# A change to a kernel

A Trainium2 kernel in raw Bass. Each change is traced through the code before it is run; then its result is given, and at the end why.

## The inputs

From the reference program:

~~~python
D_MODEL = 1024
BATCH = 1
SEQ = 1024
DEPTH = 1
SB_HEADS = 16
SB_HEAD_DIM = 64
SB_WIDTH = SB_HEADS * SB_HEAD_DIM
SB_BLOCK = 128
GLA_HEADS = 4
GLA_KEY_WIDTH = D_MODEL // 2
GLA_VALUE_WIDTH = D_MODEL
GLA_DK = GLA_KEY_WIDTH // GLA_HEADS
GLA_DV = GLA_VALUE_WIDTH // GLA_HEADS
GLA_GATE_RANK = 16
GLA_GATE_TAU = 16.0
GLA_CHUNK = 64
D_FF = -(-8 * D_MODEL // (3 * 256)) * 256
RMS_EPS = 1e-6
IN_SIZES = (SB_WIDTH, SB_WIDTH, SB_WIDTH,
            GLA_KEY_WIDTH, GLA_KEY_WIDTH, GLA_VALUE_WIDTH, GLA_VALUE_WIDTH, GLA_GATE_RANK,
            D_MODEL, D_MODEL)
IN_WIDTH = sum(IN_SIZES)
kernel_name = "hybrid_stickbreak_gla_gated_block"
_drawn_inputs = setup_inputs
def setup_inputs(seed: int = 0) -> dict:
    key = jax.random.key(seed)
    ks = jax.random.split(key, 16)
    f32 = jnp.float32
    nrm = lambda k, shape, fan_in: jax.random.normal(k, shape, f32) * (fan_in ** -0.5)
    gain = lambda k, shape: 1.0 + 0.02 * jax.random.normal(k, shape, f32)
    return {
        "x": jax.random.normal(ks[0], (BATCH, SEQ, D_MODEL), f32),
        "norm1_g": gain(ks[1], (DEPTH, D_MODEL)),
        "w_in": nrm(ks[2], (DEPTH, D_MODEL, IN_WIDTH), D_MODEL),
        "sb_q_norm_g": gain(ks[3], (DEPTH, SB_HEAD_DIM)),
        "sb_k_norm_g": gain(ks[4], (DEPTH, SB_HEAD_DIM)),
        "gla_gate_w2": nrm(ks[5], (DEPTH, GLA_GATE_RANK, GLA_KEY_WIDTH), GLA_GATE_RANK),
        "gla_gate_b": 0.1 * jax.random.normal(ks[6], (DEPTH, GLA_KEY_WIDTH), f32),
        "gla_out_norm_g": gain(ks[7], (DEPTH, GLA_DV)),
        "w_branch_sb": nrm(ks[8], (DEPTH, SB_WIDTH, D_MODEL), SB_WIDTH),
        "w_branch_gla": nrm(ks[9], (DEPTH, GLA_VALUE_WIDTH, D_MODEL), GLA_VALUE_WIDTH),
        "w_out": nrm(ks[10], (DEPTH, D_MODEL, D_MODEL), D_MODEL),
        "norm2_g": gain(ks[11], (DEPTH, D_MODEL)),
        "w_ffn_gate": nrm(ks[12], (DEPTH, D_MODEL, D_FF), D_MODEL),
        "w_ffn_up": nrm(ks[13], (DEPTH, D_MODEL, D_FF), D_MODEL),
        "w_ffn_down": nrm(ks[14], (DEPTH, D_FF, D_MODEL), D_FF),
    }
def setup_inputs(seed=0):
    import zlib
    import numpy as np
    out = dict(_drawn_inputs(seed))
    spreads = {}
    factors = {'norm1_g': 3.243,
     'sb_q_norm_g': 22.578,
     'sb_k_norm_g': 29.11,
     'gla_gate_b': 3.792,
     'gla_out_norm_g': 8.0,
     'norm2_g': 11.349}
    for name, (base, spread) in spreads.items():
        noise = np.random.default_rng([zlib.crc32(name.encode()), seed]).standard_normal(out[name].shape)
        drawn = base * np.exp(spread * noise) if base else spread * noise
        out[name] = __import__('jax').numpy.asarray(drawn.astype(out[name].dtype))
    for name, factor in factors.items():
        out[name] = (out[name] * factor).astype(out[name].dtype)
    return out
~~~

## The kernel

This version passes the check below. Parts that the changes do not touch are left out, as marked.

~~~python
from contextlib import ExitStack
import numpy as np
import concourse.bass as bass
from concourse import mybir
F32 = mybir.dt.float32
F32R = mybir.dt.float32r
I32 = mybir.dt.int32
BF16 = mybir.dt.bfloat16
ALU = mybir.AluOpType
ACT = mybir.ActivationFunctionType
AX_X = mybir.AxisListType.X
ds = bass.ds
P = 128
S = 1024
D = 1024
KT = D // P
TT = S // P
HALF = 512
NH = S // HALF
EPS = 1e-6
SB_HEADS, SB_DH = 16, 64
# ... lines 22 to 26 left out
TAU = 16.0
# ... lines 28 to 31 left out
def need(eng, sem, value):
    if isinstance(value, int) and value <= 0:
        return
    eng.wait_ge(sem, value)
class Chain:
    def __init__(self, eng, sem):
        self.eng, self.sem, self.base, self.n = eng, sem, 0, 0
# ... lines 39 to 48 left out
class Weights:
    def __init__(self, nc, ctx, name, ring):
        self.nc, self.ring, self.base = nc, ring, 0
        sb = lambda n, dt: ctx.enter_context(nc.sbuf_tensor(f"{name}_{n}", [P, ring, D], dt))
        sem = lambda n: ctx.enter_context(nc.semaphore(f"{name}_{n}"))
        self.ones = ctx.enter_context(nc.sbuf_tensor(f"{name}_ones", [P, 64], F32))
# ... lines 55 to 58 left out
    def prime_pool(self, pool):
        self.nc.gpsimd.memset(self.ones[:], 1.0).then_inc(self.rounded, 1)
        pool.wait_ge(self.rounded, 1)
        pool.sem_inc(self.ready, self.ring)
# ... lines 63 to 72 left out
    def split(self, pool, lot, step, done=None):
# ... lines 74 to 79 left out
        self.nc.gpsimd.tensor_scalar(hi[:, 64:D], raw[:, 64:D], 1.0, 0.0, ALU.mult, ALU.add).then_inc(self.rounded, 1)
        pool.wait_ge(self.rounded, self.base + lot + step + 2)
        for at in (slice(0, D // 2), slice(D // 2, D)):
# ... lines 83 to 90 left out
def project_part(nc, acc, wt, xt, half, part, parts):
    (w_hi, w_lo), (x_hi, x_lo) = wt, xt
    steps = [(a, b, k) for a, b in ((w_hi, x_hi), (w_hi, x_lo), (w_lo, x_hi)) for k in range(KT)]
    per = len(steps) // parts
    ins = None
    for n in range(part * per, (part + 1) * per):
        a, b, k = steps[n]
        ins = nc.tensor.matmul(acc, a[:, k, :], b[:, k, half * HALF:(half + 1) * HALF],
                               start=(n == 0), stop=(n == len(steps) - 1))
    return ins
def constants(nc, ctx):
    sb = lambda n, shape, dt: ctx.enter_context(nc.sbuf_tensor(n, shape, dt))
    c = {
        "ident": sb("ident", [P, P], F32), "ident_b": sb("ident_b", [P, P], BF16),
# ... lines 105 to 128 left out
    for _ in range(3):
        rsqrt_newton(nc, chain, ms, y, u)
def norm_transposed(nc, c, name, src, x, g_all, ssq, gain, hT, W, following):
# ... lines 132 to 135 left out
    with ExitStack() as ctx:
        sb = lambda n, shape, dt=F32: ctx.enter_context(nc.sbuf_tensor(f"{name}_{n}", shape, dt))
        sem = lambda n: ctx.enter_context(nc.semaphore(f"{name}_{n}"))
# ... lines 139 to 141 left out
        bank = [ctx.enter_context(nc.psum_tensor(f"{name}_t{i}", [P, 4, P], F32)) for i in range(BANKS)]
# ... lines 143 to 147 left out
        t_done = sem("t_done")
# ... lines 149 to 153 left out
        with nc.Block() as block:
            @block.sync
            def _(sp):
# ... lines 157 to 163 left out
            def _(act):
# ... lines 165 to 170 left out
                def high(i):
                    for half in range(2):
                        act.wait_ge(t_done, 2 * i + half + 1)
                        nc.scalar.copy(block_of(h_hi, i, half), bank[(2 * i + half) % BANKS][:]).then_inc(hi_done, 1)
# ... lines 175 to 184 left out
            def _(pool):
# ... lines 186 to 190 left out
            def _(dve):
                chain = Chain(dve, dve_step)
                dve.sem_inc(lo_done, BANKS)
# ... lines 194 to 199 left out
                def scale(i):
# ... lines 201 to 204 left out
                def low(i):
                    for half in range(2):
                        dve.wait_ge(hi_done, 2 * i + half + 1)
                        nc.vector.tensor_tensor(block_of(h_lo, i, half), bank[(2 * i + half) % BANKS][:],
                                                block_of(h_hi, i, half), ALU.subtract).then_inc(lo_done, 1)
# ... lines 210 to 218 left out
            def _(pe):
                pe.wait_ge(const_made, CONSTANTS)
                for i in range(TT):
                    pe.wait_ge(xg_ready, i + 1)
                    for half in range(2):
# ... lines 224 to 227 left out
                            ins = nc.tensor.transpose(bank[u][:, q, :], xg[:, i, k * P:(k + 1) * P], c["ident"][:])
                        ins.then_inc(t_done, 1)
SLOTS = 32
SCORE_SLOT = [0, 1, 2, 3, 4, 5, 6, 7, 9, 11, 12, 13, 14, 15, 16, 17]
SCORE_STEPS = [(hh, tb) for hh in range(2) for tb in range(TT)]
WEIGHT_STEPS = [(hh, g, j) for hh in range(2) for g in range(NH) for j in range(4 * g + 4)]
WEIGHT_SLOT = list(range(6, 10)) + list(range(11, 31))
NSC, NWT = len(SCORE_STEPS), len(WEIGHT_STEPS)
# ... lines 236 to 247 left out
BRANCH_SLOT = 22
BRANCH_TILES = 6
BRANCH_RING = 3
# ... lines 251 to 257 stand in the diff
        ps = lambda n, shape: ctx.enter_context(nc.psum_tensor(f"sb_{n}", shape, F32))
        sem = lambda n: ctx.enter_context(nc.semaphore(f"sb_{n}"))
        qs = [sb(f"qs{e}", [P, S], F32R) for e in range(2)]
        kh = [sb(f"kh{e}", [P, S], F32R) for e in range(2)]
        kl = [sb(f"kl{e}", [P, S], F32R) for e in range(2)]
        k_new = sb("k_new", [P, S], F32)
        q_st = sb("q_st", [P, 2, S], F32R)
        k_st = sb("k_st", [P, 2, S], F32R)
        sq = sb("sq", [P, NH, HALF], F32)
        gains = sb("gains", [P, 2], F32)
        ms = sb("ms", [P, 2, TT * 2], F32)
# ... lines 269 to 279 stand in the diff
        o_low = sb("o_low", [SB_DH, HALF], F32)
        og = sb("og", [P, BRANCH_RING, S], F32)
        G = [ps(f"g{h}", [P, HALF]) for h in range(NH)]
        Z = [z0, ps("z1", [P, S])]
        T = ps("t", [P, HALF])
        O = ps("o", [P, HALF])
        g_loaded, gains_made = sem("g_loaded"), sem("gains_made")
        g_done = [sem(f"g_done{h}") for h in range(NH)]
        g_free = [sem(f"g_free{h}") for h in range(NH)]
        sq_ready = sem("sq_ready")
        k_rs_ready = sem("k_rs_ready")
        q_scale_ready = sem("q_scale_ready")
        q_high, k_high = sem("q_high"), sem("k_high")
        split_done = sem("split_done")
# ... lines 294 to 302 stand in the diff
        vt_done = sem("vt_done")
        v_high = sem("v_high")
        v_ready = sem("v_ready")
        av_done = sem("av_done")
        o_free = sem("o_free")
# ... lines 308 to 312 left out
        g_uses = lambda it: 7 + 7 * it
        t_uses = lambda it: NWT * it
        def rows_used(it, e, tb):
            before = WEIGHT_STEPS.index((0, tb // 4, tb)) + 1
            return t_uses(it) + before + (NWT if e == 1 else NWT // 2)
# ... lines 318 to 325 left out
        with nc.Block() as block:
            @block.sync
            def _(sp):
# ... lines 329 to 346 left out
                def send_gate(half, use, row):
                    sp.wait_ge(g_free[half], use + 2)
# ... lines 349 to 352 left out
                def send_o(it):
                    sp.wait_ge(o_free, 4 * it + 5)
                    sp.dma_start(osb_t[ds(it * P, P), :], ot[:]).then_inc(ot_out, 16)
# ... lines 356 to 382 left out
                sp.wait_ge(z_done, NSC * PAIRS)
# ... lines 384 to 391 left out
            @block.gpsimd
            def _(pool):
                W.split(pool, 0, 1)
# ... lines 395 to 409 stand in the diff
                    else:
                        splits = {0: (5, 0), 10: (6, 1), 19: (7, 3), 25: (8, 6)}
                    for s in range(SLOTS):
# ... lines 413 to 420 stand in the diff
                pe.sem_inc(av_done, 2)
                pe.sem_inc(t_done, NWT)
                def fill(it_units, step, eighth, use):
# ... lines 424 to 426 left out
                    if part == 0:
                        pe.wait_ge(g_free[half], use + 1)
# ... lines 429 to 431 left out
                def mean_squares(prep, x, half, use):
                    pe.wait_ge(sq_ready, 4 * prep + 2 * x + half + 1)
                    pe.wait_ge(g_free[half], use + 1)
# ... lines 435 to 438 left out
                def spread_k_rs(prep, half, use):
                    pe.wait_ge(k_rs_ready, prep + 1)
                    pe.wait_ge(g_free[half], use + 1)
                    for t in range(TT // 2):
                        ins = nc.tensor.transpose(G[half][:, t * P:(t + 1) * P], k_rs[:, half * (TT // 2) + t, :],
                                                  c["ident"][:])
                    ins.then_inc(g_done[half], 1)
# ... lines 446 to 452 stand in the diff
                        fill(0, step, eighth, (0, 2, 5)[step])
                    if step < 2:
                        for half in range(NH):
# ... lines 456 to 461 left out
                for eighth in range(8):
                    fill(0, 3, eighth, 6)
                def scores(it, n):
# ... lines 465 to 471 stand in the diff
                    q = qs[e][:, tb * P:(tb + 1) * P]
                    for a in range(0, width, HALF):
                        b = min(a + HALF, (width + 255) // 256 * 256)
                        nc.tensor.matmul(z[:, a:b], q, kh[e][:, a:b], start=True, stop=False)
                        nc.tensor.matmul(z[:, a:b], q, kl[e][:, a:b], start=False, stop=(b < width))
                    nc.tensor.matmul(z[:, width - P:width], c["ident_b"][:], c["not_before"][:],
                                     start=False, stop=True).then_inc(z_done, 1)
                def transposes(it, m, last):
                    e, g, j = WEIGHT_STEPS[m]
# ... lines 481 to 487 stand in the diff
                    for tb in range(first, 4 * g + 4):
                        ins = nc.tensor.transpose(bank[:, (tb - 4 * g) * P:(tb - 4 * g + 1) * P],
                                                  rows[g][:, tb - 4 * g, j * P:(j + 1) * P], c["ident"][:])
                    ins.then_inc(t_done, 1)
                def weigh(it, m):
                    e, g, j = WEIGHT_STEPS[m]
                    a = max(j - 4 * g, 0) * P
                    if j == 0:
                        pe.wait_ge(o_free, 4 * it + 2 * e + g + 1)
                    pe.wait_ge(lo_ready, t_uses(it) + m + 2)
# ... lines 498 to 504 left out
                        both()
                        nc.tensor.matmul(o, v[:, j, e, 0], lo, start=False, stop=False).then_inc(av_done, 1)
# ... lines 507 to 513 stand in the diff
                        at = slice(half * HALF, (half + 1) * HALF)
                        for n, (wp, xp) in enumerate(((0, 0), (0, 1), (1, 0))):
                            nc.tensor.matmul(Z[0][:, at], w[wp][:, k, :], hT[xp][:, k, at],
                                             start=(k == 0 and n == 0), stop=False)
                def body(it, last):
                    for s in range(SLOTS):
# ... lines 520 to 526 stand in the diff
                        if not last and s in MS_SLOT and s not in MS_AFTER:
                            squares(MS_SLOT.index(s))
                        if not last and s in SPREAD_SLOT and s not in SPREAD_AFTER:
                            spread(SPREAD_SLOT.index(s))
                        at = LAST_FILL.index(s) if last and s in LAST_FILL else s
# ... lines 532 to 538 stand in the diff
                        if not last and s in SPREAD_AFTER:
                            spread(SPREAD_SLOT.index(s))
                        if done is not None:
                            weigh(it, done)
                        if last and 0 <= s - BRANCH_SLOT < BRANCH_TILES:
# ... lines 544 to 556 stand in the diff
                    nc.scalar.activation(sq[:, half, :], G[half][:], ACT.Square, scale=SB_DH ** -0.5).then_inc(sq_ready, 1)
                def high_q(prep, half):
                    need(act, stacked, 16 * STACKS * prep)
                    nc.scalar.copy(q_st[:, 0, half * HALF:(half + 1) * HALF], G[half][:]).then_inc(q_high, 1)
                def high_k(prep, half, use):
                    act.wait_ge(g_free[half], use + 2)
# ... lines 563 to 571 stand in the diff
                        act.wait_ge(av_done, used)
                    nc.scalar.copy(v[:, 4 * part:4 * part + 4, :, 0, :], v_block(part)).then_inc(v_high, 1)
                def gate(n_done, half, use):
                    act.wait_ge(g_done[half], use + 1)
                    act.wait_ge(gs_out, 16 * (NH * n_done + 1))
                    nc.scalar.activation(sq[:, half, :], G[half][:], ACT.Sigmoid).then_inc(g_free[half], 1)
                for half in range(NH):
                    square(half, 0)
                for half in range(NH):
                    square(half, 2)
                    high_q(0, half)
# ... lines 583 to 589 stand in the diff
                    gate(0, half, 6)
                def sigmoids(it, n):
                    e, tb = SCORE_STEPS[n]
# ... lines 593 to 604 stand in the diff
                    act.wait_ge(t_done, t_uses(it) + m + 1 + NWT)
                    act.wait_ge(av_done, NWT * it + m + 1)
                    nc.scalar.copy(wt_hi[:, m % 2, a:HALF], weight_bank(m, last)[:, a:HALF]).then_inc(hi_ready, 1)
                def copy_o(it, e, g):
                    m = WEIGHT_STEPS.index((e, g, 4 * g + 3))
                    act.wait_ge(av_done, 2 + NWT * it + m + 1)
                    nc.scalar.copy(o_low[:], O[SB_DH:P, :]).then_inc(half_copied, 1)
                def branch_high(i):
                    act.wait_ge(og_in[i % BRANCH_RING], 16 * (i // BRANCH_RING + 1))
                    nc.scalar.copy(hT[0][:, i, :], og[:, i % BRANCH_RING, :]).then_inc(og_high, 1)
                def body(it, last):
                    for s in range(SLOTS):
# ... lines 617 to 621 left out
                        if not last:
                            if s in (4, 8):
                                if s == 4:
                                    act.wait_ge(gs_out, 16 * (NH * (it + 1) + 1))
                                square(s // 4 - 1, g_uses(it))
                            if s in (12, 16):
                                square(s // 4 - 3, g_uses(it) + 2)
                                high_q(it + 1, s // 4 - 3)
# ... lines 630 to 636 stand in the diff
                                gate(it + 1, 0, g_uses(it) + 6)
                        elif s - 1 in LAST_FILL[3::4]:
                            i = LAST_FILL[3::4].index(s - 1)
                            gate(PAIRS + i // 2, i % 2, g_uses(it) + i // 2)
# ... lines 641 to 644 left out
                    if not last:
                        high_v(it + 1, 1, NWT * (it + 1) + 2)
                        gate(it + 1, 1, g_uses(it) + 6)
                rounds(act, PAIRS, body)
# ... lines 649 to 658 stand in the diff
                def copy_k(prep, half, use):
                    dve.wait_ge(sq_ready, 4 * prep + half + 1)
                    nc.vector.tensor_copy(k_new[:, half * HALF:(half + 1) * HALF], G[half][:]
                                          ).then_inc(g_free[half], 1)
                def low_q(prep, half):
                    dve.wait_ge(q_high, NH * prep + half + 1)
                    at = slice(half * HALF, (half + 1) * HALF)
                    nc.vector.tensor_tensor(q_st[:, 1, at], G[half][:], q_st[:, 0, at], ALU.subtract
                                            ).then_inc(g_free[half], 1)
                def copy_ms(x, half, use):
                    dve.wait_ge(g_done[half], use + 1)
                    nc.vector.tensor_reduce(ms[:, x, TT * half:TT * (half + 1)],
                                            G[half][:].rearrange("p (h d) -> p h d", d=SB_DH), AX_X, ALU.add
                                            ).then_inc(g_free[half], 1)
                def k_root(prep, use, part):
                    if part == 0:
                        chain.enter(SB_CHAIN * prep)
                        for half in range(NH):
                            dve.wait_ge(g_free[half], use + 2)
                        chain.link(nc.vector.tensor_scalar(ms[:, 0, :], ms[:, 0, :], EPS, None, ALU.add))
                        rsqrt_guess(nc, chain, ms[:, 0, :], rms[:, 0, :])
                    rsqrt_newton(nc, chain, ms[:, 0, :], rms[:, 0, :], tmp[:])
                def repeat_k_rs():
                    nc.vector.tensor_copy(k_rs[:].rearrange("p t (e d) -> p (t e) d", e=2),
                                          rms[:, 0, :, None].to_broadcast([P, TT * 2, SB_DH])).then_inc(k_rs_ready, 1)
                def q_root(use):
                    for half in range(NH):
# ... lines 686 to 695 stand in the diff
                    at = slice(half * HALF, (half + 1) * HALF)
                    nc.vector.scalar_tensor_tensor(k_new[:, at], k_new[:, at], gains[:, 0:1], G[half][:],
                                                   ALU.mult, ALU.mult).then_inc(g_free[half], 1)
                def low_k(prep, half):
                    dve.wait_ge(k_high, NH * prep + half + 1)
                    at = slice(half * HALF, (half + 1) * HALF)
                    nc.vector.tensor_tensor(k_st[:, 1, at], k_new[:, at], k_st[:, 0, at], ALU.subtract
                                            ).then_inc(split_done, 1)
                def sum_o(it, e, g):
                    dve.wait_ge(half_copied, 4 * it + 2 * e + g + 1)
# ... lines 706 to 713 stand in the diff
                    nc.vector.tensor_tensor(at[1], v_block(part), at[0], ALU.subtract).then_inc(v_ready, 1)
                for half in range(NH):
                    copy_k(0, half, 0)
# ... lines 717 to 724 left out
                    copy_ms(1, half, 3)
                for half in range(NH):
                    scale_k(half, 4)
# ... lines 728 to 741 stand in the diff
                    dve.wait_ge(hi_ready, t_uses(it) + m + 1)
                    nc.vector.tensor_tensor(wt_lo[:, m % 2, a:HALF], weight_bank(m, last)[:, a:HALF], wt_hi[:, m % 2, a:HALF],
                                            ALU.subtract).then_inc(lo_ready, 1)
                def branch_low(i):
                    dve.wait_ge(og_high, i + 1)
                    nc.vector.tensor_tensor(hT[1][:, i, :], og[:, i % BRANCH_RING, :], hT[0][:, i, :], ALU.subtract
                                            ).then_inc(og_low, 1)
                def body(it, last):
                    for s in range(SLOTS):
# ... lines 751 to 755 left out
                        if not last:
# ... lines 757 to 760 left out
                            if s in (11, 12, 13):
                                k_root(it + 1, g_uses(it) + 1, s - 11)
                            if s == 13:
                                repeat_k_rs()
                            if s in MS_SLOT:
                                i = MS_SLOT.index(s)
                                copy_ms(i // 2, i % 2, g_uses(it) + 2 * (i // 2) + 1)
                            if s in SCALE_SLOT:
# ... lines 769 to 774 stand in the diff
                                q_root(g_uses(it) + 3)
                        if done is not None and WEIGHT_STEPS[done][2] == 4 * WEIGHT_STEPS[done][1] + 3:
                            sum_o(it, *WEIGHT_STEPS[done][:2])
# ... lines 778 to 783 stand in the diff
CHUNKS = S // P
LEVELS = 8
GLA_UNITS = 6
GLA_TILES = GLA_UNITS * (GLA_HEADS + 1)
# ... lines 788 to 795 left out
def linear_attention(nc, c, hT, w_in, w2, gate_b, out_gain, ogla_t, gates_t, W, following, tail, tail_out):
    with ExitStack() as ctx:
        sb = lambda n, shape, dt=F32: ctx.enter_context(nc.sbuf_tensor(f"gla_{n}", shape, dt))
        ps = lambda n, shape: ctx.enter_context(nc.psum_tensor(f"gla_{n}", shape, F32))
        sem = lambda n: ctx.enter_context(nc.semaphore(f"gla_{n}"))
# ... lines 801 to 817 left out
        vt = sb("vt", [P, 2, S])
# ... lines 819 to 827 left out
        G = [ps(f"g{h}", [P, HALF]) for h in range(NH)]
        SC = ps("s", [P, LEVELS, P])
        O = [ps(f"o{b}", [P, HALF]) for b in range(2)]
# ... lines 831 to 839 left out
        g_free = [sem(f"g_free{h}") for h in range(NH)]
# ... lines 841 to 849 left out
        t_done, t_free = sem("t_done"), sem("t_free")
        o_done, o_free = sem("o_done"), sem("o_free")
# ... lines 852 to 857 left out
        g_uses = lambda it: 7 + (GLA_UNITS + 1) * it
# ... lines 859 to 865 left out
        with nc.Block() as block:
            @block.sync
            def _(sp):
# ... lines 869 to 898 left out
            def _(pool):
# ... lines 900 to 929 left out
            def _(pe):
                def fill(lot, step, eighth, use):
# ... lines 932 to 934 left out
                    if part == 0:
                        pe.wait_ge(g_free[half], use + 1)
# ... lines 937 to 939 left out
                def transpose_v(n, use):
# ... lines 941 to 944 left out
                        ins = nc.tensor.transpose(T[:, q * P:(q + 1) * P], vt[:, d, j * P:(j + 1) * P], c["ident"][:])
                    ins.then_inc(t_done, 1)
# ... lines 947 to 954 left out
                def next_logits(prep, half, use):
                    pe.wait_ge(w2_ready, prep + 1)
                    pe.wait_ge(g_free[half], use + 1)
                    at = slice(half * HALF, (half + 1) * HALF)
                    nc.tensor.matmul(G[half][:], w2_h[:], lr_st[:, at], start=True, stop=True).then_inc(g_done[half], 1)
                def low_rank():
                    pe.wait_ge(cleared, 3)
                    pe.wait_ge(lr_split, 2)
                    for half in range(NH):
                        pe.wait_ge(g_free[half], 2)
                        steps = [(part, k) for part in hT for k in range(KT)]
# ... lines 966 to 980 left out
                def scores(it, ch):
# ... lines 982 to 985 left out
                    nc.tensor.transpose(T[:, 0:P], k_out[:, at], c["ident"][:]).then_inc(t_done, 1)
# ... lines 987 to 991 left out
                def outputs(it, ch):
                    at, o = slice(ch * P, (ch + 1) * P), O[ch % 2][:, 0:GLA_DV]
                    pe.wait_ge(o_free, CHUNKS * it + ch + 1)
# ... lines 995 to 1004 left out
                def transpose_o(it, n):
# ... lines 1006 to 1012 left out
                    ins.then_inc(t_done, 1)
                def body(it, last):
                    for s in range(GLA_SLOTS):
# ... lines 1016 to 1021 left out
                        if not last:
                            if s in LOGIT_SLOT:
                                next_logits(it + 1, LOGIT_SLOT.index(s), g_uses(it) + 1)
                            if s in V_SLOT_GLA:
                                n = V_SLOT_GLA.index(s)
                                if n == 0:
                                    for half in range(NH):
                                        pe.wait_ge(g_free[half], use_of(it, 3) + 2)
# ... lines 1030 to 1034 left out
            def _(act):
                for sem_ in (o_free, o_free, ssq_ready):
                    act.sem_inc(sem_, 1)
                def copy_vt(d, half, use):
                    act.wait_ge(g_done[half], use + 1)
                    nc.scalar.copy(vt[:, d, half * HALF:(half + 1) * HALF], G[half][:]).then_inc(g_free[half], 1)
                def copy_r(d, half, use):
                    act.wait_ge(g_done[half], use + 1)
                    nc.scalar.copy(RT[:, d, half * HALF:(half + 1) * HALF], G[half][:]).then_inc(g_free[half], 1)
                def sigmoid_r(d):
                    nc.scalar.activation(vt[:, d, :], RT[:, d, :], ACT.Sigmoid).then_inc(r_sig, 1)
                def copy_v(n, use):
                    d, cg = n // 2, n % 2
                    act.wait_ge(t_done, use + 1)
                    nc.scalar.copy(V[:, 4 * cg:4 * cg + 4, d * P:(d + 1) * P],
                                   T[:].rearrange("p (j n) -> p j n", j=4)).then_inc(t_free, 1)
                def log_sigmoid(prep, use):
# ... lines 1052 to 1055 left out
                    nc.scalar.activation(e, e, ACT.Exp, scale=-1.0).then_inc(abs_ready, 1)
# ... lines 1057 to 1062 left out
                def next_exp(prep):
                    act.wait_ge(abs_ready, abs_uses(prep) + 2)
                    nc.scalar.activation(decay[:, 0, :], decay[:, 0, :], ACT.Exp, scale=-1.0).then_inc(abs_ready, 1)
# ... lines 1066 to 1068 left out
                def exponential(prep, task):
# ... lines 1070 to 1074 left out
                    nc.scalar.activation(e, C[:] if task == 0 else e, ACT.Exp,
                                         scale=1.0 / TAU).then_inc(e_ready, 1)
# ... lines 1077 to 1081 left out
                for half in range(NH):
                    at = slice(half * HALF, (half + 1) * HALF)
                    act.wait_ge(g_free[half], 3)
                    nc.scalar.copy(lr_st[0:LR, at], lr_t[:, at]).then_inc(lr_high, 1)
                    nc.scalar.copy(lr_st[64:64 + LR, at], lr_t[:, at]).then_inc(lr_stacked, 1)
# ... lines 1087 to 1100 left out
                def copy_kt(it, ch):
                    act.wait_ge(t_done, t_uses(it) + ch + 1)
                    nc.scalar.copy(kt[:, ch % 2, :], T[:, 0:P]).then_inc(t_free, 1)
                def copy_o(it, ch):
                    act.wait_ge(o_done, CHUNKS * it + ch + 1)
                    nc.scalar.copy(obuf[:, ch, :], O[ch % 2][:, 0:GLA_DV]).then_inc(o_free, 1)
                    act.wait_ge(o_free, CHUNKS * it + ch + 3)
# ... lines 1108 to 1110 left out
                def send_gate(n, half, use):
# ... lines 1112 to 1117 left out
                    nc.scalar.activation(dst[:, at], G[half][:], ACT.Sigmoid).then_inc(g_free[half], 1)
                    act.wait_ge(g_free[half], use + 2)
                    act.dma_start(gates_t[(10 + n) * P:(11 + n) * P, at], dst[:, at]).then_inc(out, 16)
                def body(it, last):
                    for s in range(GLA_SLOTS):
# ... lines 1123 to 1126 left out
                        if s in (1, 4):
                            if s == 1:
                                for half in range(NH):
                                    act.wait_ge(g_free[half], g_uses(it) + 1)
# ... lines 1131 to 1162 left out
            def _(dve):
                chain = Chain(dve, dve_step)
                for sem_ in (g_free[0], g_free[1], s_free, st_free):
                    dve.sem_inc(sem_, 1)
# ... lines 1167 to 1173 left out
                nc.vector.tensor_tensor(w2_st[64:P, :], w2_raw[64:P, :], w2_st[64:P, :], ALU.subtract).then_inc(w2_split, 1)
                dve.wait_ge(w2_split, 2)
                def stack_low_rank(half):
                    at = slice(half * HALF, (half + 1) * HALF)
                    dve.wait_ge(lr_half, half + 1)
                    nc.vector.tensor_tensor(lr_t[:, at], G[half][0:LR, :], lr_part[:, at], ALU.add).then_inc(g_free[half], 1)
                    dve.wait_ge(g_free[half], 3)
# ... lines 1181 to 1184 left out
                def copy_q(half, use):
                    dve.wait_ge(g_done[half], use + 1)
                    nc.vector.tensor_scalar(q_new[:, half * HALF:(half + 1) * HALF], G[half][:], GLA_DK ** -0.5,
                                            None, ALU.mult).then_inc(g_free[half], 1)
                def copy_k(half, use):
                    dve.wait_ge(g_done[half], use + 1)
                    nc.vector.tensor_copy(k_new[:, half * HALF:(half + 1) * HALF], G[half][:]
                                          ).then_inc(g_free[half], 1)
# ... lines 1193 to 1195 left out
                def cumulate(prep, use):
# ... lines 1197 to 1201 left out
                    nc.vector.tensor_scalar(e1, flat, gb_h[:], 0.0, ALU.add, ALU.min).then_inc(s_free, 1)
# ... lines 1203 to 1358 left out
    at = t % (TT // 2)
# ... lines 1360 to 1364 left out
def merge_and_project(nc, o_t, osb_out, gates_t, weights, w_out, x, y, y_in, gla_parts, gla_acc, W, merged, ssq, next_gain, gain_in,
# ... lines 1366 to 1371 left out
    with ExitStack() as ctx:
        sb = lambda n, shape, dt=F32: ctx.enter_context(nc.sbuf_tensor(f"mp_{n}", shape, dt))
        sem = lambda n: ctx.enter_context(nc.semaphore(f"mp_{n}"))
# ... lines 1375 to 1378 left out
        ps = lambda n: ctx.enter_context(nc.psum_tensor(f"mp_{n}", [P, HALF], F32))
# ... lines 1380 to 1397 left out
        def steps(eng, prologue, step):
# ... lines 1399 to 1403 left out
        with nc.Block() as block:
            @block.sync
            def _(sp):
# ... lines 1407 to 1438 left out
            def _(pool):
                def step(i, u, last):
# ... lines 1441 to 1443 left out
                    if last:
                        W.split(pool, 6 * i, 5 + 3 * u, (pe_done, base(j) + 2 * NH))
                        pool.wait_ge(gain_in, 16)
                        for t in range(POOL_WEIGHTED):
                            pool.wait_ge(out_free, tile_done(t))
                            rows, gain, dst = by_quarter(y[:, t, :]), by_quarter(gain_all[:]), xg_tile(xg, t)
# ... lines 1450 to 1454 left out
            def _(act):
# ... lines 1456 to 1471 left out
                def scale(t):
# ... lines 1473 to 1488 left out
            def _(dve):
# ... lines 1490 to 1526 left out
                def add(bank, o, done):
# ... lines 1528 to 1557 left out
            def _(pe):
# ... lines 1559 to 1580 left out
                def out_products(bank, o, b, n, start, stop):
                    hi, lo = W.hi[:, n % 2, :], W.lo[:, n % 2, :]
                    rows, cols = slice(o // NH * P, (o // NH + 1) * P), slice((o % NH) * HALF, (o % NH + 1) * HALF)
# ... lines 1584 to 1619 left out
def norm_and_feed_forward(nc, c, ssq, y, g_all, xg, work, raw_g, raw_in, w_gate, w_up, w_down, out):
# ... lines 1621 to 1632 left out
    G, U = 0, 1
    with ExitStack() as ctx:
        sb = lambda n, shape, dt=F32, stack=ctx: stack.enter_context(nc.sbuf_tensor(f"ff_{n}", shape, dt))
        sem = lambda n: ctx.enter_context(nc.semaphore(f"ff_{n}"))
# ... lines 1637 to 1659 left out
        ps = lambda n: ctx.enter_context(nc.psum_tensor(f"ff_{n}", [P, HALF], F32))
# ... lines 1661 to 1696 left out
        with nc.Block() as block:
            @block.sync
            def _(sp):
# ... lines 1700 to 1722 left out
            def _(pool):
# ... lines 1724 to 1793 left out
            def _(act):
                def scale(tile):
# ... lines 1796 to 1894 left out
            def _(dve):
# ... lines 1896 to 1976 left out
                def add(n, ch):
# ... lines 1978 to 2007 left out
            def _(pe):
                def flip(bank, tile, x):
                    for q in range(KH):
                        ins = nc.tensor.transpose(tr[bank][:, q, :], xg_tile(xg, tile)[:, x, q, :], c["ident"][:])
# ... lines 2012 to 2057 left out
                def down_block(ch):
                    for n, (nh, t) in enumerate(D_GROUPS):
# ... lines 2060 to 2066 left out
                        rows = slice(t % 4 * P, (t % 4 + 1) * P)
# ... lines 2068 to 2083 left out
def layer(nc, x, norm1_g, w_in, sb_q_norm_g, sb_k_norm_g, gla_gate_w2, gla_gate_b, gla_out_norm_g,
# ... lines 2085 to 2088 left out
    with ExitStack() as ctx:
        sb = lambda stack, n, shape, dt=F32: stack.enter_context(nc.sbuf_tensor(n, shape, dt))
# ... lines 2091 to 2098 left out
        with ExitStack() as branches:
            W = Weights(nc, branches, "w", 2)
            g_all = sb(branches, "g_all", [P, D])
            ot = g_all
            ot_out = branches.enter_context(nc.semaphore("sb_ot_out"))
            ot_read = branches.enter_context(nc.semaphore("gla_ot_read"))
            with ExitStack() as heads:
# ... lines 2106 to 2116 left out
                z0 = heads.enter_context(nc.psum_tensor("z0", [P, S], F32))
# ... lines 2118 to 2143 left out
~~~

## The check

Each version is built for the chip and then run in the instruction-level simulator with its race detector on. The run must end, and the outputs must be finite and agree with the reference within bounds. A version can fail by a data race, a semaphore race, a deadlock, NaN or inf, wrong values, a read of memory that it has not written, or a refusal by the build. The simulator fills memory that was never written with NaN and refuses most reads of bytes that still belong to an earlier tile.

## Change 1, to the kernel above

~~~diff
--- before.py
+++ after.py
@@ -251,7 +251,7 @@
 SPREAD_AFTER = [14, 18]
 SCALE_SLOT = [14, 19]
 HIGH_K_SLOT = [15, 20]
-SCORE_AFTER = 1
+SCORE_AFTER = (1,)
 def stick_breaking(nc, c, hT, w_in, qk_gains, osb_t, gates_t, W, following, ot, ot_out, ot_read, ogla_t, z0, y, y_in):
     with ExitStack() as ctx:
         sb = lambda n, shape, dt: ctx.enter_context(nc.sbuf_tensor(f"sb_{n}", shape, dt))
@@ -269,11 +269,11 @@
         rms = sb("rms", [P, 2, TT * 2], F32)
         tmp = sb("tmp", [P, TT * 2], F32)
         k_rs = sb("k_rs", [P, TT, P], F32)
-        q_scale = sb("q_scale", [P, 2, TT * 2], F32)
-        vt = sb("vt", [P, S], F32)
+        q_scale = sb("q_scale", [P, TT * 2], F32)
+        vt = sb("vt", [P, S + 1], F32)
+        steps = k_rs[:].rearrange("p t c -> p (t c)")
+        ends = sb("ends", [SB_DH, 2, TT], F32)
         v = sb("v", [P, TT, 2, 2, SB_DH], F32R)
-        rest = sb("rest", [P, 2, S + 1], F32)
-        beta = sb("beta", [P, 2, S], F32)
         rows = [sb(f"rows{g}", [P, 4, HALF * (g + 1)], F32) for g in range(NH)]
         wt_hi = sb("wt_hi", [P, 2, HALF], F32R)
         wt_lo = sb("wt_lo", [P, 2, HALF], F32R)
@@ -294,9 +294,10 @@
         half_copied = sem("half_copied")
         stacked = sem("stacked")
         z_done = sem("z_done")
-        z_free = sem("z_free")
-        row_ready = sem("row_ready")
+        rest_ready = sem("rest_ready")
         scanned = sem("scanned")
+        vt_copied = sem("vt_copied")
+        ends_ready = sem("ends_ready")
         t_done = sem("t_done")
         hi_ready = sem("hi_ready")
         lo_ready = sem("lo_ready")
@@ -395,15 +396,6 @@
                 W.split(pool, 0, 2, (g_done[1], 1))
                 W.split(pool, 0, 3, (g_done[1], 3))
                 W.split(pool, 0, 4, (g_done[1], 6))
-                for _ in range(2):
-                    pool.sem_inc(row_ready, 1)
-                def weights(it, n):
-                    e, tb = SCORE_STEPS[n]
-                    width = (tb + 1) * P
-                    pool.wait_ge(scanned, NSC * it + n + 1)
-                    pool.wait_ge(t_done, rows_used(it, e, tb))
-                    nc.gpsimd.tensor_tensor(rows[tb // 4][:, tb % 4, 0:width], beta[:, n % 2, 0:width],
-                                            rest[:, n % 2, 1:width + 1], ALU.mult).then_inc(row_ready, 1)
                 def body(it, last):
                     if last:
                         splits = {0: (5, 0), LAST_FILL[7] + 2: (6, 1), LAST_FILL[15] + 2: (7, 2)}
@@ -413,8 +405,6 @@
                         if s in splits:
                             step, uses = splits[s]
                             W.split(pool, units(it), step, (g_done[1], g_uses(it) + uses))
-                        if s - 1 in SCORE_SLOT:
-                            weights(it, SCORE_SLOT.index(s - 1))
                 rounds(pool, PAIRS, body)
             @block.tensor
             def _(pe):
@@ -446,7 +436,7 @@
                 def transpose_v(part, copied):
                     pe.wait_ge(g_free[part], copied)
                     for j in range(4 * part, 4 * part + 4):
-                        ins = nc.tensor.transpose(Z[1][:, j * P:(j + 1) * P], vt[:, j * P:(j + 1) * P], c["ident"][:])
+                        ins = nc.tensor.transpose(Z[1][:, j * P:(j + 1) * P], steps[:, j * P:(j + 1) * P], c["ident"][:])
                     ins.then_inc(vt_done, 1)
                 for step in range(3):
                     for eighth in range(8):
@@ -465,7 +455,7 @@
                     e, tb = SCORE_STEPS[n]
                     if n == 0:
                         pe.wait_ge(stacked, 16 * STACKS * (it + 1))
-                    pe.wait_ge(z_free, NSC * it + n + 1)
+                    pe.wait_ge(scanned, NSC * it + n + 1)
                     if n == 1:
                         pe.wait_ge(v_ready, 2 * (it + 1))
                     z, width = Z[n % 2], (tb + 1) * P
@@ -481,7 +471,7 @@
                     bank = weight_bank(m, last)
                     first = max(j, 4 * g)
                     if j == 0:
-                        pe.wait_ge(row_ready, 2 + NSC * it + 8 * e + 4 * g + 4)
+                        pe.wait_ge(scanned, 2 + NSC * it + 8 * e + 4 * g + 4)
                     if last and m == TAIL_STEP:
                         pe.wait_ge(g_free[0], g_uses(it) + LAST_GATES + 1)
                     pe.wait_ge(lo_ready, t_uses(it) + m + (0 if last and m >= TAIL_STEP else 1))
@@ -507,7 +497,7 @@
                 def branch_tile(it, k):
                     if k == 0:
                         W.take(pe, units(it), 6)
-                        pe.wait_ge(z_free, 2 + NSC * it + NSC - 1)
+                        pe.wait_ge(scanned, 2 + NSC * it + NSC - 1)
                     pe.wait_ge(og_low, k + 1)
                     w = W.tile(6)
                     for half in range(NH):
@@ -520,7 +510,7 @@
                         m, done = step_in(s), step_in(s - 1)
                         if m is not None:
                             transposes(it, m, last)
-                        if s in SCORE_SLOT and s != SCORE_AFTER:
+                        if s in SCORE_SLOT and s not in SCORE_AFTER:
                             scores(it, SCORE_SLOT.index(s))
                         squares = lambda i: mean_squares(it + 1, i // 2, i % 2, g_uses(it) + 2 * (i // 2) + 1)
                         spread = lambda i: spread_k_rs(it + 1, i, g_uses(it) + 4)
@@ -532,7 +522,7 @@
                         u, eighth = slot_of_unit(at)
                         if s in LAST_FILL if last else u < 4:
                             fill(units(it), FIRST_UNITS + u, eighth, g_uses(it) + (u if last else (0, 2, 5, 6)[u]))
-                        if s == SCORE_AFTER:
+                        if s in SCORE_AFTER:
                             scores(it, SCORE_SLOT.index(s))
                         if not last and s in MS_AFTER:
                             squares(MS_SLOT.index(s))
@@ -544,13 +534,11 @@
                             branch_tile(it, s - BRANCH_SLOT)
                         if not last and s in V_SLOT:
                             if s == V_SLOT[0]:
-                                pe.wait_ge(z_free, NSC * (it + 1) + 2)
+                                pe.wait_ge(scanned, NSC * (it + 1) + 2)
                             transpose_v(V_SLOT.index(s), g_uses(it) + 7)
                 rounds(pe, PAIRS, body)
             @block.scalar
             def _(act):
-                for sem_ in (z_free, z_free):
-                    act.sem_inc(sem_, 1)
                 act.sem_inc(gs_out, 16)
                 def square(half, use):
                     act.wait_ge(g_done[half], use + 1)
@@ -563,9 +551,10 @@
                     need(act, stacked, 16 * STACKS * prep)
                     at = slice(half * HALF, (half + 1) * HALF)
                     nc.scalar.copy(k_st[:, 0, at], k_new[:, at]).then_inc(k_high, 1)
-                def copy_vt(half, use):
+                def copy_vt(prep, half, use):
                     act.wait_ge(g_done[half], use + 1)
-                    nc.scalar.copy(vt[:, half * HALF:(half + 1) * HALF], G[half][:]).then_inc(g_free[half], 1)
+                    need(act, ends_ready, 2 * prep)
+                    nc.scalar.copy(vt[:, 1 + half * HALF:1 + (half + 1) * HALF], G[half][:]).then_inc(vt_copied, 1)
                 def high_v(prep, part, used=None):
                     act.wait_ge(vt_done, 2 * prep + part + 1)
                     if used is not None:
@@ -583,7 +572,7 @@
                 for half in range(NH):
                     high_k(0, half, 4)
                 for half in range(NH):
-                    copy_vt(half, 5)
+                    copy_vt(0, half, 5)
                 for part in range(2):
                     high_v(0, part)
                 for half in range(NH):
@@ -593,12 +582,9 @@
                     if n == 0:
                         act.wait_ge(q_scale_ready, it + 1)
                     act.wait_ge(z_done, NSC * it + n + 1)
-                    act.wait_ge(row_ready, NSC * it + n + 1)
                     width = (tb + 1) * P
-                    scale = [q_scale[:, x, 2 * tb + e:2 * tb + e + 1] for x in range(2)]
-                    nc.scalar.activation(rest[:, n % 2, 0:width], Z[n % 2][:, 0:width], ACT.Sigmoid, scale=scale[0])
-                    nc.scalar.activation(beta[:, n % 2, 0:width], Z[n % 2][:, 0:width], ACT.Sigmoid,
-                                         scale=scale[1]).then_inc(z_free, 1)
+                    nc.scalar.activation(Z[n % 2][:, 0:width], Z[n % 2][:, 0:width], ACT.Sigmoid,
+                                         scale=q_scale[:, 2 * tb + e:2 * tb + e + 1]).then_inc(rest_ready, 1)
                 def wt_high(it, m, last):
                     e, g, j = WEIGHT_STEPS[m]
                     a = max(j - 4 * g, 0) * P
@@ -630,7 +616,7 @@
                             if s in HIGH_K_SLOT:
                                 high_k(it + 1, HIGH_K_SLOT.index(s), g_uses(it) + 4)
                             if s in (20, 24):
-                                copy_vt((s - 20) // 4, g_uses(it) + 5)
+                                copy_vt(it + 1, (s - 20) // 4, g_uses(it) + 5)
                             if s == V_SLOT[1] + 1:
                                 high_v(it + 1, 0, NWT * it + (NWT - 4) + 2)
                             if s == 28:
@@ -649,10 +635,10 @@
             @block.vector
             def _(dve):
                 chain = Chain(dve, dve_step)
-                for sem_ in (g_free[0], g_free[1], lo_ready, o_free):
+                for sem_ in (g_free[0], g_free[1], lo_ready, o_free, scanned, scanned):
                     dve.sem_inc(sem_, 1)
                 dve.sem_inc(ot_out, 16)
-                nc.vector.memset(rest[:], 1.0)
+                nc.vector.memset(vt[:, 0:1], 0.0).then_inc(vt_copied, 1)
                 dve.wait_ge(g_loaded, 64)
                 nc.vector.tensor_tensor(gains[:, 0:1], gains[:, 0:1], gains[:, 1:2], ALU.mult).then_inc(gains_made, 1)
                 dve.wait_ge(gains_made, 1)
@@ -686,10 +672,8 @@
                         dve.wait_ge(g_free[half], use + 2)
                     chain.link(nc.vector.tensor_scalar(ms[:, 1, :], ms[:, 1, :], EPS, None, ALU.add))
                     rsqrt(nc, chain, ms[:, 1, :], rms[:, 1, :], tmp[:])
-                    for x in range(2):
-                        ins = nc.vector.tensor_scalar(q_scale[:, x, :], rms[:, 1, :], (-1, 1)[x] * SB_DH ** -0.5,
-                                                      None, ALU.mult)
-                    ins.then_inc(q_scale_ready, 1)
+                    nc.vector.tensor_scalar(q_scale[:], rms[:, 1, :], -(SB_DH ** -0.5), None, ALU.mult
+                                            ).then_inc(q_scale_ready, 1)
                     assert chain.n == SB_CHAIN
                 def scale_k(half, use):
                     dve.wait_ge(g_done[half], use + 1)
@@ -706,8 +690,21 @@
                     if e == 0 and g == 0:
                         dve.wait_ge(ot_read, 16 * NH)
                         dve.wait_ge(ot_out, 16 * (it + 1))
-                    nc.vector.tensor_tensor(ot[e * SB_DH:(e + 1) * SB_DH, g * HALF:(g + 1) * HALF],
-                                            O[0:SB_DH, :], o_low[:], ALU.add).then_inc(o_free, 1)
+                    dve.wait_ge(ends_ready, 2 * (it + 1))
+                    for tb in range(4 * g, 4 * g + 4):
+                        at = slice((tb - 4 * g) * P, (tb - 4 * g + 1) * P)
+                        ins = nc.vector.scalar_tensor_tensor(ot[e * SB_DH:(e + 1) * SB_DH, tb * P:(tb + 1) * P],
+                                                             O[0:SB_DH, at], ends[:, e, tb:tb + 1], o_low[:, at],
+                                                             ALU.add, ALU.add)
+                    ins.then_inc(o_free, 1)
+                def differ(prep, half, use):
+                    dve.wait_ge(vt_copied, 1 + 2 * prep + half + 1)
+                    at = slice(half * HALF, (half + 1) * HALF)
+                    nc.vector.tensor_tensor(steps[:, at], vt[:, at], G[half][:], ALU.subtract
+                                            ).then_inc(g_free[half], 1)
+                def take_ends(prep):
+                    for e in range(2):
+                        nc.vector.tensor_copy(ends[:, e, :], vt[e * SB_DH:(e + 1) * SB_DH, P::P]).then_inc(ends_ready, 1)
                 def low_v(prep, part):
                     dve.wait_ge(v_high, 2 * prep + part + 1)
                     at = [v[:, 4 * part:4 * part + 4, :, x, :] for x in range(2)]
@@ -728,14 +725,19 @@
                 for half in range(NH):
                     low_k(0, half)
                 q_root(3)
+                for half in range(NH):
+                    differ(0, half, 5)
+                take_ends(0)
                 for part in range(2):
                     low_v(0, part)
                 def row(it, n):
                     e, tb = SCORE_STEPS[n]
-                    width, b = (tb + 1) * P, n % 2
-                    dve.wait_ge(z_free, 2 + NSC * it + n + 1)
-                    back = rest[:, b, width - 1::-1] if width == S + 1 else rest[:, b, 0:width][:, ::-1]
-                    nc.vector.tensor_tensor_scan(back, back, back, 1.0, ALU.mult, ALU.bypass).then_inc(scanned, 1)
+                    width = (tb + 1) * P
+                    dve.wait_ge(rest_ready, NSC * it + n + 1)
+                    dve.wait_ge(t_done, rows_used(it, e, tb))
+                    nc.vector.tensor_tensor_scan(rows[tb // 4][:, tb % 4, 0:width][:, ::-1], Z[n % 2][:, 0:width][:, ::-1],
+                                                 W.ones[:, 0:1].to_broadcast([P, width]), 1.0, ALU.mult, ALU.bypass
+                                                 ).then_inc(scanned, 1)
                 def wt_low(it, m, last):
                     e, g, j = WEIGHT_STEPS[m]
                     a = max(j - 4 * g, 0) * P
@@ -769,6 +771,8 @@
                                 scale_k(SCALE_SLOT.index(s), g_uses(it) + 4)
                             if s in HIGH_K_SLOT:
                                 low_k(it + 1, HIGH_K_SLOT.index(s))
+                            if s in (20, 24):
+                                differ(it + 1, (s - 20) // 4, g_uses(it) + 5)
                             if s == V_SLOT[1] + 1:
                                 low_v(it + 1, 0)
                             if s == 29:
@@ -778,6 +782,7 @@
                         if last and 0 <= s - SPLIT_SLOT < KT:
                             branch_low(s - SPLIT_SLOT)
                     if not last:
+                        take_ends(it + 1)
                         low_v(it + 1, 1)
                 rounds(dve, PAIRS, body)
 GLA_SLOTS = 48
~~~

### Trace

1. Hunks in order.
 - `SCORE_AFTER` becomes a tuple; its two tests become `not in` and `in`.
 - SBUF: `q_scale` loses a plane, `vt` gets column 1024, `steps` aliases `k_rs`, `ends` [64,2,8] is new, `rest` and `beta` go.
 - Semaphores: `z_free`, `row_ready` go; `rest_ready`, `vt_copied`, `ends_ready` come.
 - Pool loses `weights`.
 - PE: `transpose_v` reads `steps`; five waits move to `scanned`.
 - ACT: `copy_vt` writes shifted and increments `vt_copied`; `sigmoids` works in place in PSUM `Z`.
 - DVE: `scanned` primed by 2, `vt` column 0 zeroed, `q_root` one plane, `sum_o` four instructions, new `differ` and `take_ends`, `row` scans from `Z` into `rows`.

2. Is the arithmetic the same? The old weight was beta_j times the product of rest after j. With R_j the product of rest from j to the end, it equals R_{j+1} - R_j, as beta = 1 - rest. Summed against v: sum of R_j (v_{j-1} - v_j), plus v_{width-1}. `vt[:, 0]` is 0 and `vt[:, 1+j]` is v_j, so `vt[:, at]` minus `G[half]` is v_{j-1} - v_j. `P::P` on 1025 columns picks 128, 256, ..., 1024: eight values v_127 ... v_1023. `sum_o` adds `ends[:, e, tb]` to block tb. The scale is negative, and masked scores, formerly rest 1 and beta 0, still give rest 1 and telescope away. Everything stays fp32 with the high and low parts kept. The values agree.

3. Operand legality. The scan takes one PSUM tensor (`Z`) and one SBUF tensor (`W.ones` broadcast), output in SBUF; the Trainium skill's PSUM page allows one PSUM tensor input. `mult` then `bypass` already gave a running product with three equal operands, so bypass passes the product. The in-place sigmoid writes fp32, a 4-byte dtype, as that page requires. In `sum_o` the PSUM input is `O`; `ends` and `o_low` both start at partition 0. `differ` has one PSUM input. `take_ends` has one input, at partition 0 or 64. SBUF shrinks by about 16 KiB per partition. Nothing illegal is found.

4. `W.ones` is filled by `memset(self.ones[:], 1.0)` in `prime_pool`, where Pool waits on `rounded` before incrementing `ready`. Scan 0 follows score matmuls on projections made from W tiles, so the fill precedes it. Whether another left-out line rewrites `ones` is not visible.

5. `Z` handshake. `scanned` starts at 2. `scores(0,0)` waits 1, `scores(0,1)` 2, `scores(0,2)` 3, met by scan 0 on the same `Z[0]`. Middle: `scores(0,9)` waits 10, so scans 0..7 are done. Last: n = 15 waits 16, scans 0..13. Each score waits for scan n-2. The sigmoid waits `z_done` n+1 and the scan waits `rest_ready` n+1, so PE, ACT and DVE touch a `Z` in turn. `transpose_v` waits for all 16 scans, NSC*(it+1)+2; `branch_tile` for 2+16it+15, scan 14 on `Z[0]`. Closed.

6. `rows` to PE: at j = 0 `transposes` waits 2+16it+8e+4g+4. For e=0,g=0 that is 6, scans 0..3; for e=1,g=1 it is 18, all. Back edge: `row` waits `t_done` at `rows_used`, which Pool did before.

7. Can that wait on DVE deadlock? For e=1, tb=4 (n=12, slot 14) `before` is 8+1 = 9, so `transposes` m=8 must finish; `WEIGHT_SLOT[8]` is 15. PE slot 15 waits `lo_ready` m+1 = 9, which with 1 primed needs `wt_low` 0..7; `wt_low(7)` belongs to slot 14. If DVE issues `row(12)` in slot 14 after `wt_low(7)`, it advances. If `row` comes first, DVE waits for PE and PE for DVE. The same tight fit holds for n=13 (m=9, slot 16), n=14 (m=10, 17), n=15 (m=11, 18). The order stands in left-out DVE lines. PE calls `transposes` before `scores` in a slot; no printed line shows the DVE order.

8. Further edges of that cycle. `transposes` opens the PE slot, so later work in slot 15 does not delay m=8. In slot 14 the PE needs `spread` 0 (`SPREAD_AFTER = [14, 18]`): `k_rs_ready` comes from DVE slot 13, and `g_free` from `copy_ms` of the first q half, whose slot is left out. Slot 13 or earlier is safe. The second half needs mean squares at slot 17 or later if its `low_q` stands in DVE slot 16; those constants are left out too. For n = 8 the wait is on m=0 (slot 6), and e=0 rows wait on the previous pair's transposes. The printed lines show no cycle, but this is narrow.

9. `vt`: `differ(0,0)` waits `vt_copied` 2: the memset plus the first copy. Could two copies meet it without the memset? The memset is an early DVE instruction, and the ACT copies follow later DVE increments through `g_free` and PE; the Trainium skill states DVE's queue is strict FIFO. Half 1 waits 3 and reads columns 512..1023, column 512 from half 0's copy. For prep 1, `copy_vt` waits `ends_ready` 2, after `differ` and `take_ends` of prep 0 in the DVE queue.

10. `G` release: `g_free` use 5 now comes from `differ` in place of `copy_vt`, one increment still, so later counts hold. ACT finishes reading `G[half]` before DVE does, because `differ` waits for the copy. The DVE slot 20 `differ` needs ACT slot 20, which needs use 5 of `G`; no back edge from ACT's copy to it appears.

11. `steps` over `k_rs`: `differ` half 0 writes t = 0..3, which `spread_k_rs` half 0 read before `g_done` use+4; `copy_vt` waits a later `g_done`. `repeat_k_rs` of the next body follows `low_v(it+1, 1)`, which waits `v_high`, which follows `vt_done`. Closed both ways.

12. `ends` is rewritten at the end of body it; the last weight slot is 30, so the last `sum_o` is in slot 31, ahead on the same engine. `sum_o` waits `ends_ready` 2(it+1), i.e. 2 at the first pair. Only the last of its four instructions increments `o_free`, after the others in the FIFO. `q_scale` is rewritten by `q_root`; `row(15)` waits `rest_ready` 16, so if `q_root` is later on DVE the sigmoids have read it.

13. Forecast: the identity, counts and aliasing hold. The riskiest new access is `row` writing `rows` from DVE, guarded by `dve.wait_ge(t_done, rows_used(it, e, tb))`; it fits the schedule by one slot if `wt_low` precedes `row`. A deadlock there is the main alternative. A pass is the more likely result.

Verdict before the run: it passes the check (chance of passing: 69 in 100).

### Result

The version failed with a data race.

~~~text
RaceCondition: Single-core race (core 0)
WRITE(sb_ends) without proper synchronization with prior op READ(sb_ends) which is DVE instruction #689, but this WRITE is only synchronized with DVE instructions through #688.
Prior Instruction I-5909 : DVE TensorScalarPtr wait:S[sb_ends_ready]>=R[DVE_tmp_5631] out=[dt.float32@g_all_set+66048:[[1024, 64], [1, 128]]] in=[dt.float32@sb_o_set:[[512, 64], [1, 128]], dt.float32@sb_ends_set+12:[[16, 64], [1, 1]], dt.float32@sb_o_low_set:[[512, 64], [1, 128]]] op0=AluOpType.add reverse0=False op1=AluOpType.add reverse1=False apply_transpose=False is_tensor_scalar_addr=False is_scalar_tensor_tensor=True is_tensor_tensor_scan=False negate_second_output=False 
Current Instruction I-5914 : DVE TensorCopy out=[dt.float32@sb_ends_set+8:[[16, 64], [1, 8]]] in=[dt.float32@sb_vt_set+65728:[[1025, 64], [128, 8]]]  update:S[sb_ends_ready]++1
~~~

## Trying a fix

The message names two DVE instructions. The prior one is in `sum_o`: its `sb_ends_set+12` and output column 512 give e = 1, tb = 4, the first of the four for g = 1. The current one is the e = 1 copy of `take_ends` (`sb_ends_set+8`), synchronized only through DVE #688 while the read is #689. `sum_o` waits `ends_ready` before reading, but no wait on its last `o_free` increment precedes `take_ends(it + 1)`. Step 12 took place in the DVE queue for order; the check wants a semaphore. `take_ends`, new with the change, set it off. `o_free` starts at 1 and gains four per pair, so rewriting for `prep` needs `4 * prep + 1`. Waiting inside `take_ends` covers every call. The printed accesses of `steps`, `vt` and `q_scale` already pass through waits.

~~~diff
--- before.py
+++ after.py
@@ -704,4 +704,5 @@
                                             ).then_inc(g_free[half], 1)
                 def take_ends(prep):
+                    dve.wait_ge(o_free, 4 * prep + 1)
                     for e in range(2):
                         nc.vector.tensor_copy(ends[:, e, :], vt[e * SB_DH:(e + 1) * SB_DH, P::P]).then_inc(ends_ready, 1)
~~~

For `prep` 0 the wait asks for 1, which priming supplies. For `prep` 1 it asks for 5, reached by the fourth `sum_o` of pair 0, already issued on DVE, so it cannot wait on later work. That increment follows all four reads of its `sum_o`, and the count repeats by four per pair. The remaining risk is a second fault in the last body, whose score, tail and branch steps the stopped run may not have reached. Chance of passing: 83 in 100.

The patched version passed the check.

The run confirms that waiting for `o_free` at `4 * prep + 1` closes the race and that no later fault stops the check; the patched version was not run on a chip. That the fourth `sum_o` of a pair stands before `take_ends` rests on `step_in`, which is in left-out lines; the run met no deadlock at that wait. The patch cures the fault: it adds the missing order from the last read of `ends` to its rewrite. It gives up only the freedom to start `take_ends` before the pair's last `sum_o` completes, and keeps the whole change.

## Why change 1 failed

The deciding rule is the checker's, from its message: DVE queue order alone does not order a write after an earlier DVE read; a semaphore wait or an explicit drain has to. Before the change there was no `ends`: `sum_o` read only `O` and `o_low`, and the waits through `av_done`, `half_copied` and `o_free` guarded those.

Chip harm is unclear. The Trainium skill calls DVE strict FIFO, yet its VectorE page says the DRAIN does not make a same-engine read-after-write safe; the case here is a write after a read.

The trace in hindsight. Step 12 went wrong. It reached the right pair of accesses and closed it with "ahead on the same engine". Queue position was taken for completion, without asking which semaphore `take_ends` waits on.

The printed code showed that DVE waits on its own work: `dve.wait_ge(gains_made, 1)` follows a DVE write of `gains`, and `sum_o` waits `ends_ready`, which only DVE increments. The read had that wait; the rewrite did not.

Step 12's sentence on `o_free` is true but was used only for the waiters that semaphore already had, though it was the one needed here. Step 7 counts the transposes correctly (9 for tb=4), and the patched version, which leaves `row` as it was, met no deadlock. Step 13's ranking of that as the main risk missed the fault. Step 1 also miscounts, without effect on the verdict: the diff moves four PE waits to `scanned` (in `scores`, `transposes`, `branch_tile` and at `V_SLOT[0]`), not five.

To carry over. When a change has a buffer read by one DVE instruction and rewritten by a later one, find the semaphore wait, direct or through another engine, or the explicit drain, that carries the completion of the last read to the rewrite.
